# A change to a kernel

A Trainium2 kernel in raw Bass. Each change is traced through the code before it is run; then its result is given, and at the end why.

## The inputs

From the reference program:

~~~python
D_MODEL = 1024
BATCH = 1
SEQ = 256
DEPTH = 2
MEM_LEN = 256
EPS = 1e-6
RW_HEAD = 64
RW_HEADS = D_MODEL // RW_HEAD
RW_DECAY_LORA = 64
RW_AAA_LORA = 64
RW_MV_LORA = 32
RW_GN_EPS = 64e-5
GDN_HEAD = 128
GDN_HEADS = D_MODEL // GDN_HEAD
GDN_CONV = 4
GDN_CHUNK = 64
MLA_HEADS = 8
MLA_HEAD = D_MODEL // MLA_HEADS
MLA_Q_RANK = 256
MLA_KV_RANK = 256
IDX_HEADS = 8
IDX_HEAD = 64
TOPK_MAX = 256
Q_BLOCK = 128
XA_HEADS = 4
XA_HEAD = D_MODEL // XA_HEADS
D_FF = 2816
N_EXPERTS = 8
TOP_K = 2
D_FF_EXPERT = 3584
N_DENSE = (DEPTH + 1) // 2
N_MOE = DEPTH // 2
A_SPLITS = (D_MODEL, D_MODEL, D_MODEL, RW_DECAY_LORA, RW_AAA_LORA)
B_SPLITS = (3 * D_MODEL, GDN_HEADS, GDN_HEADS)
C_SPLITS = (MLA_Q_RANK, MLA_KV_RANK, IDX_HEAD, IDX_HEADS)
A_IN = sum(A_SPLITS)
B_IN = sum(B_SPLITS)
C_IN = sum(C_SPLITS)
G_IN = 3 * D_MODEL
D_IN = A_IN + B_IN + C_IN + G_IN
kernel_name = 'hybrid_rwkv7_gdn_dsa_moe_block'
~~~

The reference program's inputs, by name, type and shape:

~~~text
x: float32 [1, 256, 1024]
mem: float32 [1, 256, 1024]
norm_mix: float32 [2, 1024]
w_in: float32 [2, 1024, 9944]
rw_mu: float32 [2, 3200]
rw_w0: float32 [2, 1024]
rw_w2: float32 [2, 64, 1024]
rw_a0: float32 [2, 1024]
rw_a2: float32 [2, 64, 1024]
rw_k_k: float32 [2, 1024]
rw_k_a: float32 [2, 1024]
rw_r_k: float32 [2, 16, 64]
rw_gn_g: float32 [2, 1024]
rw_gn_b: float32 [2, 1024]
rw_v0: float32 [1, 1024]
rw_v1: float32 [1, 1024, 32]
rw_v2: float32 [1, 32, 1024]
gdn_conv: float32 [2, 4, 3072]
gdn_A_log: float32 [2, 8]
gdn_dt_bias: float32 [2, 8]
gdn_norm_g: float32 [2, 128]
mla_q_norm: float32 [2, 256]
mla_w_uq: float32 [2, 256, 1024]
mla_kv_norm: float32 [2, 256]
mla_w_uk: float32 [2, 256, 8, 128]
mla_w_uv: float32 [2, 256, 8, 128]
idx_w_q: float32 [2, 256, 512]
idx_k_g: float32 [2, 64]
idx_k_b: float32 [2, 64]
w_mix_out: float32 [2, 1024, 1024]
mem_norm: float32 [1024]
norm_xattn: float32 [2, 1024]
xa_w_q: float32 [2, 1024, 1024]
xa_w_kv: float32 [2, 1024, 2048]
xa_w_o: float32 [2, 1024, 1024]
norm_ffn: float32 [2, 1024]
ffn_w_gate: float32 [1, 1024, 2816]
ffn_w_up: float32 [1, 1024, 2816]
ffn_w_down: float32 [1, 2816, 1024]
moe_router: float32 [1, 1024, 8]
moe_w_gate: float32 [1, 8, 1024, 3584]
moe_w_up: float32 [1, 8, 1024, 3584]
moe_w_down: float32 [1, 8, 3584, 1024]
final_norm: float32 [1024]
~~~

## The kernel

This version passes the check below. Parts that the changes do not touch are left out, as marked.

~~~python
import itertools
import math
from contextlib import ExitStack
import numpy as np
import concourse.bass as bass
from concourse import mybir
F32 = mybir.dt.float32
F32R = mybir.dt.float32r
ALU = mybir.AluOpType
ACT = mybir.ActivationFunctionType
AX = mybir.AxisListType
P = 128
D = 1024
T = 256
LAYERS = 2
KT = D // P
# ... lines 17 to 31 left out
SLOT = 2048
MIX_SLOTS = 4
TAPS = 260
# ... lines 35 to 38 left out
A_CHUNKS = 12
# ... lines 40 to 77 left out
SEMS = ("in_dma par_dma mem_dma wl_dma slot0 slot1 slot2 slot3 slot4 slot5 weights_used "
        "dve_step act_step norm_ss norm_ms norm_sd rout_dma norm_xn norm_x0 norm_r norm_T feat_ready feat_half x_new "
        "x_hi x_lo mix_hi mix_lo proj_full proj_evac raw_free gate_sig rkv_ready vlow_full vlow vres_full vres_sig vres_done "
# ... lines 81 to 90 left out
class Counter:
# ... lines 92 to 95 left out
    def inc(self, name):
        self.sent[name] = self.sent.get(name, 0) + 1
        self.latest = name
        return self.sems[name], 1
    def last(self):
        return self.sems[self.latest], self._at(self.latest, self.sent[self.latest])
    def need(self, name, k=1, spare=0, view=None):
        n = self.seen[name, view] = self.seen.get((name, view), 0) + k
        return self._at(name, n - spare) if n > spare else None
    def skip(self, name, k, view=None):
        self.seen[name, view] = self.seen.get((name, view), 0) + k
# ... lines 107 to 115 left out
def build(nc, x, mem, consts, params, w_in, w2, a2, v1, v2, w_uq, w_uk, w_uv, w_qI, w_mix, xa_q, xa_kv, xa_o,
          ff_g, ff_u, ff_d, router, me_g, me_u, me_d, final_norm, v_first, out):
    ctx = ExitStack()
    with ctx:
        def sb(name, shape):
            return ctx.enter_context(nc.sbuf_tensor(name, shape, F32))
        S = {n: ctx.enter_context(nc.semaphore(n)) for n in SEMS}
# ... lines 123 to 128 left out
        RINGF = MIX_SLOTS * SLOT + 27 * TAPS
        ring = sb("ring", [P, RINGF])
# ... lines 131 to 133 left out
        rout = sb("rout", [P, KT, NE])
        rtmp = sb("rtmp", [P, 64])
        small = sb("small", [P, 80])
        yacc = sb("yacc", [P, KT, T])
        MIXF = 28608
        NORM_AT = 16384
        arena = sb("arena", [P, MIXF])
        arena_end = nc.sbuf_base
# ... lines 142 to 148 stand in the diff
            v = buf[:, start:start + math.prod(shape)]
            names = "abcd"[:len(shape)]
            if len(shape) > 1:
                v = v.rearrange(f"p ({' '.join(names)}) -> p {' '.join(names)}", **dict(zip(names, shape)))
            return v
        def area(*shape):
            nonlocal at
            v = view(arena, at, *shape)
            at += math.prod(shape)
            assert at <= MIXF
            return v
        yflat = yacc[:, :, :].rearrange("p a b -> p (a b)")
        xn = view(arena, NORM_AT, TT, D)
        sqj = view(arena, NORM_AT + TT * D, D)
# ... lines 163 to 168 stand in the diff
        gate_rw = tmp[:, 8:16, :]
        lora, vlo = area(T), area(T)
        vf_at = at
        ZR, BKt, Vad, GA, GB, XT = (area(4, 4, P) for _ in range(6))
        vfirst = view(arena, vf_at, KT, T)
        Ym1 = area(4, P)
        def tw(i):
            return tmp[:, 2 * i:2 * i + 2, :]
# ... lines 177 to 180 left out
        X1, BK, VV = view(yflat, 0, 4, P), view(yflat, 512, 8, P), view(yflat, 1536, 4, P)
# ... lines 182 to 185 left out
        gbt = view(arena, 22 * T, TT, 16)
# ... lines 187 to 196 left out
        gVU, gW = area(2, 4, P), view(arena, ab_at, 4, T)
# ... lines 198 to 206 left out
        gt_b = view(arena, inv_at, 10, T)
        kq_b, dec_b = view(arena, ab_at, TT, 2, P), view(arena, ab_at + 512, TT, P)
# ... lines 209 to 222 left out
        wI = view(rtmp, 0, TT, 8)
# ... lines 224 to 237 left out
        def parts(*shape):
            a = area(math.prod(shape)).bitcast(mybir.dt.bfloat16)
            return [view(a, i * math.prod(shape), *shape) for i in range(2)]
# ... lines 241 to 247 left out
        xtok = view(area(2 * D).bitcast(BF16), 0, 2, TT, D)
        pick = view(area(TT * T).bitcast(BF16), 0, 2, TT, T)
        ident_b = area(P // 2).bitcast(BF16)
        gpick, GT = area(TT, T), area(TT, T)
        xg = view(area(2 * KT * T).bitcast(BF16), 0, 2, 2, KT, T)
        sil = view(yflat, 0, 4, 2, T)
        yT = view(arena, NORM_AT, KT, T)
# ... lines 255 to 262 left out
        def b4(ap, n=4):
            return ap.unsqueeze(1).to_broadcast([ap.shape[0], n, ap.shape[1]])
        def bk(i, lo=0, w=512):
            return bank[i][:, lo:lo + w]
        def bk4(i):
            return bank[i][:, :].rearrange("p (a b) -> p a b", a=4)
        def slot_ap(s):
            return ring[:, s * SLOT:(s + 1) * SLOT]
# ... lines 271 to 326 left out
        def col_chunk(w, c0, n=512):
            k = w.shape[0] // P
# ... lines 329 to 398 left out
        def view_of(shape):
            return lambda b: view(ring, b * FFN_SLOT, *shape)
        class Stream:
            def __init__(self):
                self.n, self.last, self.count = 0, {}, [0] * MIX_SLOTS
# ... lines 404 to 448 left out
        def _(sp):
# ... lines 450 to 452 left out
            def load(chunk, slots, rounds=0):
# ... lines 454 to 456 left out
                landed[s] += 16 * sum(1 + (src.shape[-1] < shape[1]) for _, shape, src, _, _ in chunk)
                mix_due.append(landed[s])
                for col, shape, src, p0, np_ in chunk:
                    dst = slot_ap(s)[p0:p0 + np_, col:col + math.prod(shape)].rearrange("p (k n) -> p k n", k=shape[0])
                    sp.dma_start(dst[:, :, 0:src.shape[-1]], src).then_inc(S[f"slot{s}"], 16)
                    if src.shape[-1] < shape[1]:
                        sp.dma_start(dst[:, :, src.shape[-1]:], src).then_inc(S[f"slot{s}"], 16)
            nff = [0]
            def ring_free(l, base):
# ... lines 466 to 469 left out
                elif b < MIX_SLOTS:
# ... lines 471 to 477 left out
            for l in range(LAYERS):
# ... lines 479 to 481 left out
                for i, ch in enumerate(mix_chunks(l)):
# ... lines 483 to 485 left out
                    if not l and i == MIX_SLOTS:
                        sp.dma_start(rout[:, :, :], rows(router)).then_inc(S["rout_dma"], 16)
                    if i == MIX_SLOTS:
# ... lines 489 to 494 left out
                    load(ch, MIX_SLOTS)
                base = nff[0]
                if l == 0:
                    for ch in ffn_chunks(ff_g[0], ff_u[0], ff_d[0], FF):
                        b = ring_free(0, base)
                        for _, shape, src, _, _ in ch:
                            sp.dma_start(view(ring, b * FFN_SLOT, *shape), src).then_inc(S[f"slot{b}"], 16)
            def load_moe(chunks):
                for dst, src in chunks:
                    b = ring_free(1, base)
                    sp.dma_start(dst(b), src).then_inc(S[f"slot{b}"], 16)
# ... lines 506 to 521 left out
        def _(pe):
# ... lines 523 to 526 left out
            def tr(o, i_):
                return tr_(o, i_, C("ident")[0:i_.shape[0], 0:i_.shape[0]])
            held = [False]
            def release(i):
                if owed[0] and not held[0]:
                    i.then_inc(S["weights_used"], owed[0])
                    owed[0] = 0
            def chunk(slots):
                s, _ = pe_s.next(slots)
                pe.wait_ge(S[f"slot{s}"], next(mix_seen))
                return slot_ap(s)
            def unread(n, b):
# ... lines 539 to 551 stand in the diff
                    pe.wait_ge(S["proj_evac"], due)
                return bk(7, 0, 256)
            def side_slots(l):
                first = c.seen["proj_evac", None]
                for n, (b, last) in enumerate(side_banks(l)):
                    c.need("proj_evac", 1)
                    if last is None:
                        pe.wait_ge(S["proj_evac"], first)
# ... lines 560 to 566 left out
            def proj(w, ntiles, src, kt=KT):
                for j in range(ntiles):
                    o = proj_slot()
                    for k in range(kt):
                        m = mm(o, w[:, k, j * P:(j + 1) * P], src[:, k, :], start=k == 0, stop=k == kt - 1)
                        if k == 0:
                            release(m)
                        if k == kt - 1:
                            m.then_inc(S["proj_full"], 1)
            def proj_chunks(n, src):
                for _ in range(n):
                    w = chunk(MIX_SLOTS).rearrange("p (k n) -> p k n", k=KT)
                    proj(w, 2, src)
                    owed[0] += 1
            nsplit = [0]
            def proj_parts(n):
                for _ in range(n):
                    s = pe_s.pos % MIX_SLOTS
                    chunk(MIX_SLOTS)
                    if nsplit[0] % (A_CHUNKS - 1) == 0:
                        pe.wait_ge(S["x_hi"], c.need("x_hi", 2))
# ... lines 588 to 601 stand in the diff
            def proj_tok(w, src, kt, quarters):
                for t in range(TT):
                    for q in range(quarters):
                        o = proj_slot()
                        for k in range(kt):
                            m = mm(o, src[:, k, t * P:(t + 1) * P], w[:, k, q * 256:(q + 1) * 256], start=k == 0, stop=k == kt - 1)
                            if k == 0:
                                release(m)
                            if k == kt - 1:
                                m.then_inc(S["proj_full"], 1)
            def norm(used=True, spare=0):
                unread(spare, 2)
                for t, done in enumerate(("norm_x0", "norm_xn")):
                    pe.wait_ge(S[done], c.need(done))
                    for k in range(KT):
                        m = tr(bk(4 + k // 2, (k % 2) * 256 + t * P, P), xn[:, t, k * P:(k + 1) * P])
                        if not k and not t:
                            release(m)
# ... lines 620 to 624 left out
            def invert(sets, corners=None):
# ... lines 626 to 631 left out
                for i, (nt, xt_, vu, w) in enumerate(sets):
                    for q in range(4):
                        for h, p_ in enumerate(HALF):
                            m = mm(quarter(bk(2 + i), q)[p_], nt[h][:, q, :], C("eye2")[p_], start=not q, stop=True, skip_group_check=True)
                    m.then_inc(S["inv_F"], 1)
                for i, (nt, xt_, vu, w) in enumerate(sets):
# ... lines 638 to 640 left out
                    mm(straight[:, :, 64:P], C("ident"), b4(C("eye2"), 2), start=True, stop=True, skip_group_check=True)
                    for h, p_ in enumerate(HALF):
                        mm(straight[p_, :, 0:64], C("eye2")[p_], nt[h][:, 0:2], start=False, stop=True, skip_group_check=True)
                for i, (nt, xt_, vu, w) in enumerate(sets):
                    _, crossed = inv_halves(i)
                    pe.wait_ge(S["inv_W"], c.need("inv_W"))
                    mm(crossed[:, :, 64:P], C("ident"), b4(C("eye2"), 2), start=False, stop=True, skip_group_check=True)
                    for h, p_ in enumerate(HALF):
                        m = mm(crossed[HALF[1 - h], :, 0:64], C("eye2")[p_], nt[h][:, 2:4], start=False, stop=True, skip_group_check=True)
                    m.then_inc(S["inv_V"], 1)
                for b in range(LEVELS):
                    last = b == LEVELS - 1
                    for i, (nt, xt_, vu, w) in enumerate(sets):
                        pe.wait_ge(S["inv_VU"], c.need("inv_VU"))
                        pe.wait_ge(S["inv_VX"], c.need("inv_VX"))
                        if not last:
                            for q in range(4):
                                for h, p_ in enumerate(HALF):
                                    m = mm(quarter(bk(2 + i), q)[p_], vu[p_, q, 0:64], w[p_, b % 2, 64 * q:64 * q + 64], start=False, stop=True, skip_group_check=True)
# ... lines 660 to 662 left out
                    for i, (nt, xt_, vu, w) in enumerate(sets):
                        if not last:
                            pe.wait_ge(S["inv_W"], c.need("inv_W"))
                        for q in (0, 2, 1, 3):
                            for h, p_ in enumerate(HALF):
                                m = mm(inv_v(i, q, h)[:, f], w[p_, b % 2, 64 * q:64 * q + 64], vu[p_, q, f], start=False, stop=True, skip_group_check=True)
# ... lines 669 to 671 left out
                if corners is not None:
                    for i, (nt, xt_, vu, w) in enumerate(sets):
                        for k in range(4):
                            m = mm(quarter(bk(2 + i), k)[0:64], xt_[0:64, k, 0:64], C("eye2")[0:64], start=not k, stop=True, skip_group_check=True)
                        m.then_inc(S["inv_F"], 1)
                        for k in range(4):
                            m = mm(quarter(bk(4 + i), k)[0:64], gB[64:P, i, 0, k, :], xt_[64:P, k, 64:P], start=not k, stop=True, skip_group_check=True)
                        m.then_inc(S["inv_V"], 1)
                    yield 0
                    for i in range(len(sets)):
                        pe.wait_ge(S["inv_W"], c.need("inv_W"))
                        pe.wait_ge(S["inv_VU"], c.need("inv_VU"))
                        for k in range(4):
                            m = mm(quarter(bk(2 + i), k)[0:64], gB[0:64, i, 0, k, :], gB[0:64, i, 1, k, :], start=not k, stop=True, skip_group_check=True)
# ... lines 686 to 688 left out
            def dense_beside(chunks, slot, step, src=feat):
                for _ in range(chunks):
                    w = chunk(MIX_SLOTS).rearrange("p (k n) -> p k n", k=KT)
                    for j in range(2):
                        o = slot()
                        for k in range(KT):
                            m = mm(o, w[:, k, j * P:(j + 1) * P], src[:, k, :], start=k == 0, stop=k == KT - 1)
                            if k == 0:
                                release(m)
# ... lines 698 to 704 left out
            def values_beside():
                for _ in range(4):
                    w = chunk(MIX_SLOTS).rearrange("p (k n) -> p k n", k=KT)
                    for t in range(TT):
                        o = proj_slot()
                        for k in range(KT):
                            m = mm(o, memf[:, k, t * P:(t + 1) * P], w[:, k, :], start=k == 0, stop=k == KT - 1)
                            if k == 0:
                                release(m)
# ... lines 714 to 718 left out
            def gate_and_latent_beside():
                yield from dense_beside(6, side_slot, 2)
                w = chunk(MIX_SLOTS)
                o = side_slot()
                for k in range(KT):
                    m = mm(o, w[:, k * P:(k + 1) * P], feat[:, k, :], start=k == 0, stop=k == KT - 1)
                    if k == 0:
                        release(m)
# ... lines 727 to 739 left out
            def gdn_beside(l):
# ... lines 741 to 743 left out
                w = chunk(MIX_SLOTS)[:, 0:128].rearrange("p (k n) -> p k n", k=KT)
                slot()
                b = side_banks(l)[24][0]
                for k in range(KT):
                    for h in range(2):
                        m = mm(bk(b, h * T, T)[32 * h:32 * h + 8], w[:, k, 8 * h:8 * h + 8], feat[:, k, :], start=k == 0, stop=k == KT - 1)
                        if h == 0 and k == 0:
                            release(m)
# ... lines 752 to 804 left out
            def rwkv(l):
                side = gdn_beside(l)
                proj_chunks(1, feat)
                if l:
                    proj_parts(A_CHUNKS - 1)
                else:
                    proj_parts(1)
                    norm(False)
                    proj_parts(A_CHUNKS - 2)
                    pe.wait_ge(S["feat_ready"], c.need("feat_ready", 4))
                    pe.wait_ge(S["feat_half"], c.need("feat_half", 4))
                w = chunk(MIX_SLOTS)
# ... lines 817 to 819 left out
                if l:
                    w = chunk(MIX_SLOTS)
                    pe.wait_ge(S["rkv_ready"], c.need("rkv_ready"))
                    for k in range(KT):
                        m = mm(bk(2, 0, T)[0:32], w[:, 32 * k:32 + 32 * k], rkv[:, 16 + k, :], start=k == 0, stop=k == KT - 1)
                        if k == 0:
                            release(m)
# ... lines 827 to 871 left out
            def recur_rw(g):
# ... lines 873 to 875 left out
                def right(q):
                    for i, h in heads:
                        z, k = HALF[h], HALF[1 - h]
                        m = mm(part(2, i, h), (GA, GB)[h][k, i, q, z], Vad[k, i, q, z], start=not i, stop=True, skip_group_check=True)
                    return m
                right(0).then_inc(S["rc_P1"], 1)
                for q in range(RW_CHUNKS):
# ... lines 883 to 885 left out
                    for i, h in heads:
                        z = HALF[h]
                        m = mm(part(3, i, h), XT[z, i, q, z], Rz[z, i, :], start=not i, stop=True, skip_group_check=True)
# ... lines 889 to 893 left out
                    if more:
                        for i, h in heads:
                            z = HALF[h]
                            m = mm(part(4, i, h), BKt[:, i, q, z], Vad[:, i, q, z], start=not i, stop=True, skip_group_check=True)
# ... lines 898 to 900 left out
                    for i, h in heads:
                        z, r = HALF[h], HALF[1 - h]
                        m = mm(part(5, i, h), Vad[:, i, q, z], (GA, GB)[h][:, i, q, r], start=not i, stop=True, skip_group_check=True)
                    if q:
                        for i, h in heads:
                            z, r = HALF[h], HALF[1 - h]
                            m = mm(part(5, i, h), St[z, i, :], ZR[z, i, q, r], start=False, stop=True, skip_group_check=True)
                    m.then_inc(S["rc_P2"], 1)
                    if more:
                        pe.wait_ge(S["rc_Sn"], c.need("rc_Sn"))
                        for i, h in heads:
                            z = HALF[h]
                            m = mm(part(2, i, h), ZR[z, i, q + 1, z], Sst[(q + 1) % 2][z, i, :], start=False, stop=True, skip_group_check=True)
# ... lines 914 to 1068 left out
            def mla(l, keys):
# ... lines 1070 to 1088 left out
                w = chunk(MIX_SLOTS)
                proj_tok(w.rearrange("p (k n) -> p k n", k=2), cqk[:, 2:4], 2, 4)
                owed[0] += 1
                w = chunk(MIX_SLOTS)
# ... lines 1093 to 1106 left out
            def to_residual(src, merging=False):
                for i in range(4):
                    h, half = i // 2, i % 2
                    w = chunk(MIX_SLOTS).rearrange("p (k n) -> p k n", k=4)
                    for t in range(TT):
                        for k in range(4):
# ... lines 1113 to 1116 left out
                            if k == 0:
                                release(m)
# ... lines 1119 to 1129 left out
            def weights_of(*shape):
# ... lines 1131 to 1133 left out
                return [view(w_parts[b][i], 0, *shape) for i in range(2)]
            def ffn(steps):
                for f in range(steps):
                    wg = weights_of(KT, 2 * P)
                    wu = weights_of(KT, 2 * P)
                    for j in range(2):
                        b = ngu[0] % 4
                        ngu[0] += 1
                        due = c.need("act_t", 1, spare=4, view="bank")
                        if due is not None:
                            pe.wait_ge(S["act_t"], due)
                        for col, w in ((0, wg), (T, wu)):
                            for n, (wi, xi) in enumerate(PASSES):
                                for k in range(KT):
# ... lines 1148 to 1150 left out
                                    m = mm(bk(b, col, T), w[wi][:, k, j * P:(j + 1) * P], feat_parts[xi][:, k, :],
# ... lines 1152 to 1159 left out
                    for j in range(2):
                        pe.wait_ge(S["act_t"], c.need("act_t"))
                        for t in range(TT):
                            for h in range(2):
                                for n, (wi, xi) in enumerate(PASSES):
                                    m = mm(bk(4 + 2 * t + h), act_parts[xi][:, nact[0] % 4, t * P:(t + 1) * P],
                                           wd[wi][:, j, h * 512:(h + 1) * 512],
# ... lines 1167 to 1210 left out
            def moe():
                busy = [None]
                width = [pe.shape_register(e) for e in range(2)]
                counts = [pe.value_load(widths[0:1, e:e + 1], min_val=LEAST, max_val=T) for e in range(NE)]
                def part_of(*shape):
# ... lines 1216 to 1218 left out
                    return [view(w_parts[b][i], 0, *shape) for i in range(2)]
                def up(n, phase):
                    e = n // STEPS
                    w = part_of(4, FE_STEP), part_of(4, FE_STEP)
                    for p in range(2):
# ... lines 1224 to 1231 left out
                        for j in range(2):
                            o = bk(fill_ % 3, j * T, T).shape_from_register(width[e % 2])
                            col = (2 * p + j) * P
                            for i, (wi, xi) in enumerate(PASSES):
                                for k in range(KT):
                                    m = mm(o, w[k // 4][wi][:, k % 4, col:col + P], xg[:, e % 2, xi, k, :].shape_from_register(width[e % 2]),
                                           start=i == 0 and k == 0, stop=i == 2 and k == KT - 1)
                        m.then_inc(S["mo_used"], 1)
                def down(n, h):
# ... lines 1241 to 1246 left out
                    for d in range(KT):
                        o = bk(3 + d // 2, (d % 2) * T, T).shape_from_register(width[e % 2])
                        for j in range(2):
                            for i, (wi, xi) in enumerate(PASSES):
                                m = mm(o, w[wi][:, j, d * P:(d + 1) * P],
                                       act_parts[xi][:, 2 * (pair % 4) + j, :].shape_from_register(width[e % 2]),
                                       start=f == 0 and h == 0 and j == 0 and i == 0 and d % 2 == 0,
                                       stop=f == STEPS - 1 and h == 1 and j == 1 and i == 2 and d % 2 == 1, skip_group_check=True)
# ... lines 1255 to 1295 left out
                for n in range(NE * STEPS):
                    if n % STEPS == 0:
                        e = n // STEPS
                        pe.move_shape([width[e % 2]], [[(1, counts[e])]])
# ... lines 1300 to 1368 left out
        def _(act):
            c = Counter(S)
            sc = nc.scalar
            def norm(src, gain, l, dst, x_new=(0, 0)):
                norm_scale(src, dst is None, x_new)
                if dst is not None:
                    norm_gain(gain, l, dst)
# ... lines 1376 to 1402 left out
            def norm_gain(gain, l, dst):
                for k in range(KT // 2):
# ... lines 1405 to 1407 left out
                    sc.activation(dst[:, k, :], bk(4 + k // 2, (k % 2) * 256, T), ACT.Copy, scale=pc(l, gain, k)).then_inc(*c.inc("feat_ready"))
                c.skip("norm_T", 2)
            nproj = [0]
            def side_evac(dst, src, **kw):
                act.wait_ge(S["proj_full"], c.need("proj_full"))
                act.wait_ge(*c.last())
                sc.activation(dst, src, ACT.Copy, **kw).then_inc(*c.inc("proj_evac"))
            def evac(dst, f=ACT.Copy, **kw):
                n = nproj[0] % 2
# ... lines 1417 to 1423 stand in the diff
                    if h:
                        act.wait_ge(S["feat_half"], c.need("feat_half", 4))
                    act.wait_ge(*c.last())
                    sc.activation(x_hi[:, 4 * h:4 * h + 4, :], feat[:, 4 * h:4 * h + 4, :], ACT.Copy).then_inc(*c.inc("x_hi"))
            def mix_high(l, n):
                act.wait_ge(S[f"slot{n % MIX_SLOTS}"], mix_due[l * len(list(mix_chunks(0))) + n])
                act.wait_ge(*c.last())
                sc.activation(mix_hi[n % 3][:, :], slot_ap(n % MIX_SLOTS), ACT.Copy).then_inc(*c.inc("mix_hi"))
# ... lines 1432 to 1461 left out
            def values_beside():
                for n in range(8):
                    i, t = n // 2, n % 2
                    yield
                    evac(vt_x[:, t, i * 256:(i + 1) * 256])
                    yield
            def side_gates(dst, units, banks=(7,) * KT):
                for j in range(KT):
                    for _ in range(units - 1):
                        yield
                    side_evac(dst[:, j, :], bk(banks[j], 0, T))
# ... lines 1473 to 1487 left out
            def gates(dst):
                for i in range(2):
                    act.wait_ge(*c.last())
                    sc.activation(dst[:, 4 * i:4 * i + 4, :], dst[:, 4 * i:4 * i + 4, :], ACT.Sigmoid).then_inc(*c.inc("gate_sig"))
            def front_rw(l, cp):
# ... lines 1493 to 1498 left out
                def turned(dst):
                    act.wait_ge(S["rw_tr"], c.need("rw_tr"))
                    act.wait_ge(*c.last())
                    sc.activation(dst, bk4(6), ACT.Copy).then_inc(*c.inc("rw_tm"))
# ... lines 1503 to 1547 left out
                for q in range(RW_CHUNKS):
                    yield
                    act.wait_ge(S["rc_P2"], c.need("rc_P2"))
                    act.wait_ge(*c.last())
                    sc.activation(branch[:, 4 * g:4 * g + 4, 64 * q:64 * q + 64], bk(5, 0, T).rearrange("p (a b) -> p a b", a=4), ACT.Copy).then_inc(*c.inc("rc_Of"))
                    yield
            def rwkv(l):
                for n in range(25):
# ... lines 1556 to 1562 stand in the diff
                        norm_gain("mem_norm", 0, memf)
                        c.skip("feat_half", 4)
                act.wait_ge(S["raw_free"], c.need("raw_free", 0))
                side = gdn_beside(l)
                if l == 0:
                    sc.dma_start(v_first.rearrange("p (a b) -> p a b", a=KT), rkv[:, 16:24, :]).then_inc(S["mem_dma"], 16)
                act.wait_ge(*c.last())
                sc.activation(lora[0:64, :], lora[0:64, :], ACT.Tanh).then_inc(*c.inc("rkv_ready"))
# ... lines 1571 to 1706 left out
            def keys_beside():
                for n in range(KT):
                    yield
                    evac(kf_x[:, n, :])
# ... lines 1711 to 1765 left out
            def mla(l, keys):
# ... lines 1767 to 1775 left out
                for n in range(8):
                    evac(qf[:, n, :], scale=P ** -0.5)
                for n in range(8):
                    evac(kf[:, n, :])
                for n in range(8):
                    evac(vt[:, n // 4, (n % 4) * 256:(n % 4 + 1) * 256])
                for n in range(4):
                    evac(qI[:, n, :])
# ... lines 1784 to 1791 left out
                for n in range(8):
                    evac(gate_ml[:, n, :])
# ... lines 1794 to 1796 left out
            def xattn(l):
                for n in range(8):
                    evac(qf[:, n, :], scale=256 ** -0.5)
# ... lines 1800 to 1802 left out
            def high_part():
# ... lines 1804 to 1810 left out
                sc.activation(w_parts[b][0], ring[:, b * FFN_SLOT:(b + 1) * FFN_SLOT], ACT.Copy).then_inc(*c.inc("w_hi"))
# ... lines 1812 to 1822 left out
            def moe():
                made = [2]
                def hi():
# ... lines 1826 to 1831 left out
                    sc.activation(w_parts[b][0], ring[:, b * FFN_SLOT:(b + 1) * FFN_SLOT], ACT.Copy).then_inc(S["w_hi"], 1)
# ... lines 1833 to 1941 left out
        def _(dve):
# ... lines 1943 to 1946 left out
            def norm(src, gain=None, l=0, dst=None):
                norm_scale(src)
                norm_gain(gain, l, dst)
# ... lines 1950 to 1955 left out
            def scale_last(t):
                dve.wait_ge(S["norm_ss"], c.need("norm_ss"))
                v.tensor_scalar(small[:, 2 + t:3 + t], small[:, t:t + 1], 1.0 / D, EPS, ALU.mult, ALU.add).then_inc(*c.inc("norm_ms"))
# ... lines 1959 to 1962 left out
            def norm_scale(src):
                dve.wait_ge(S["norm_ss"], c.need("norm_ss", 2))
                v.tensor_scalar(small[:, 2:4], small[:, 0:2], 1.0 / D, EPS, ALU.mult, ALU.add).then_inc(*c.inc("norm_ms"))
# ... lines 1966 to 1971 left out
            def norm_gain(gain, l, dst):
                c.skip("norm_T", 2)
                for k in range(KT // 2, KT):
                    if k % 2 == 0:
                        dve.wait_ge(S["norm_T"], c.need("norm_T"))
                    v.tensor_scalar(dst[:, k, :], bk(4 + k // 2, (k % 2) * 256, T), pc(l, gain, k), None, ALU.mult).then_inc(*c.inc("feat_half"))
                    dve.wait_ge(*c.last())
            def x_low():
                for h in range(2):
                    dve.wait_ge(S["x_hi"], c.need("x_hi"))
                    k = slice(4 * h, 4 * h + 4)
                    v.tensor_tensor(x_lo[:, k, :], feat[:, k, :], x_hi[:, k, :].bitcast(F32), ALU.subtract).then_inc(*c.inc("x_lo"))
                    dve.wait_ge(*c.last())
            def mix_low(n):
                dve.wait_ge(S["mix_hi"], c.need("mix_hi"))
                v.tensor_tensor(mix_lo[n % MIX_SLOTS][:, :], slot_ap(n % MIX_SLOTS), mix_hi[n % 3][:, :].bitcast(F32), ALU.subtract).then_inc(*c.inc("mix_lo"))
# ... lines 1988 to 1991 left out
            def convs(l):
                for n in range(24):
                    dst = qkv[:, n, 0:T]
                    dve.wait_ge(S["proj_evac"], c.need("proj_evac"))
                    v.tensor_scalar(dst, qkv[:, n + 1, 0:T], pc(l, "conv", n), None, ALU.mult).then_inc(*c.inc("dve_step"))
                    dve.wait_ge(*c.last())
                    for i in range(1, 4):
                        if i == 2:
                            yield
                        v.scalar_tensor_tensor(dst, qkv[:, n + 1, i:i + T], pc(l, "conv", 24 * i + n), dst,
                                                 ALU.mult, ALU.add).then_inc(*c.inc("raw_free" if i == 3 else "dve_step"))
                        dve.wait_ge(*c.last())
                    yield
            def gated(g, first):
                c.skip("proj_evac", KT)
                for i in range(2):
                    t = slice(4 * i, 4 * i + 4)
                    dve.wait_ge(S["gate_sig"], c.need("gate_sig"))
                    v.tensor_tensor(yacc[:, t, :] if first else branch[:, t, :], g[:, t, :], branch[:, t, :], ALU.mult).then_inc(*c.inc("dve_step"))
                    dve.wait_ge(*c.last())
                    if not first:
                        v.tensor_tensor(yacc[:, t, :], yacc[:, t, :], branch[:, t, :], ALU.add).then_inc(*c.inc("dve_step"))
# ... lines 2014 to 2045 left out
            def front_rw(l, cp):
# ... lines 2047 to 2056 left out
                for p in range(2):
                    v.tensor_scalar(bon[:, p, :], icl[:, p, :], -1.0, pc(l, "k_a", j + p), ALU.add, ALU.mult).then_inc(*c.inc("dve_step"))
                    dve.wait_ge(*c.last())
                v.scalar_tensor_tensor(kx, bon, 1.0, k_, ALU.add, ALU.mult).then_inc(*c.inc("dve_step"))
# ... lines 2061 to 2065 left out
                v.tensor_tensor_scan(cum.rearrange("p a b -> p (a b)"), C("cumask"), sig.rearrange("p a b -> p (a b)"), 0.0, ALU.mult, ALU.add).then_inc(*c.inc("dve_step"))
# ... lines 2067 to 2071 left out
                v.tensor_tensor(k_, bank[0][:, :].rearrange("p (a b) -> p a b", a=2), v_, ALU.mult).then_inc(*c.inc("dve_step"))
                dve.wait_ge(*c.last())
                dve.wait_ge(S["rw_sqrt"], c.need("rw_sqrt"))
                v.tensor_tensor(kk, kk, nrm, ALU.mult).then_inc(*c.inc("dve_step"))
                dve.wait_ge(*c.last())
                v.tensor_tensor(icl, kk, icl, ALU.mult).then_inc(*c.inc("dve_step"))
# ... lines 2078 to 2084 left out
                    v.tensor_tensor(BK[p_, :, za], split(icl, p_), split(cum, p_), ALU.mult).then_inc(*c.inc("dve_step"))
                    dve.wait_ge(*c.last())
                    v.tensor_tensor(BK[p_, :, zb], split(kx, p_), split(cum, p_), ALU.mult).then_inc(*c.inc("dve_step"))
# ... lines 2088 to 2095 left out
                    v.tensor_copy(wc[:, s + p, :], dec_[:, p, 63:T:64]).then_inc(*c.inc("dve_step"))
# ... lines 2097 to 2102 left out
                    dve.wait_ge(*c.last())
                    v.tensor_tensor(GB[:, s + p], bk4(1), b4(C("maskGB")), ALU.mult).then_inc(*c.inc("rw_N"))
                    dve.wait_ge(*c.last())
                    yield
                    yield
            def rwkv(l):
                pad_raw()
# ... lines 2110 to 2115 stand in the diff
                    dve.wait_ge(*c.last())
                    if n % 2 and n // 2 + 3 < A_CHUNKS:
                        mix_low(n // 2 + 3)
                    if not l and n == 3:
                        norm_gain("mem_norm", 0, memf)
                for p_, o_ in (HALF, HALF[::-1]):
                    v.memset(XT[p_, :, :, o_], 0.0).then_inc(*c.inc("dve_step"))
                    dve.wait_ge(*c.last())
                if l:
                    dve.wait_ge(S["mem_dma"], 48)
                    for j in range(KT):
                        d = tmp[:, 2 + j % 2, :]
                        v.tensor_tensor(d, vfirst[:, j, :], rkv[:, 16 + j, :], ALU.subtract).then_inc(*c.inc("dve_step"))
                        dve.wait_ge(*c.last())
                        dve.wait_ge(S["vres_sig"], c.need("vres_sig"))
                        v.tensor_tensor(d, d, tmp[:, j % 2, :], ALU.mult).then_inc(*c.inc("dve_step"))
                        dve.wait_ge(*c.last())
                        v.tensor_tensor(rkv[:, 16 + j, :], rkv[:, 16 + j, :], d, ALU.add).then_inc(*c.inc("vres_done"))
# ... lines 2134 to 2153 left out
                for i in range(4):
                    o, m = branch[:, 2 * i:2 * i + 2, :], tmp[:, 2 * i:2 * i + 2, :]
                    dve.wait_ge(S["gn_m"], c.need("gn_m"))
                    v.scalar_tensor_tensor(o, b2(GN_BANK[i]), -1.0 / 64, o, ALU.mult, ALU.add).then_inc(*c.inc("dve_step"))
# ... lines 2158 to 2160 left out
                for i in range(4):
                    dve.wait_ge(S["gn_m"], c.need("gn_m"))
                    v.tensor_scalar(tmp[:, 2 * i:2 * i + 2, :], b2(GN_BANK[i]), 1.0 / 64, GN_EPS, ALU.mult, ALU.add).then_inc(*c.inc("gn_var"))
                    dve.wait_ge(*c.last())
                for i in range(4):
                    o = branch[:, 2 * i:2 * i + 2, :]
                    dve.wait_ge(S["gn_sd"], c.need("gn_sd"))
                    v.tensor_tensor(o, o, tmp[:, 2 * i:2 * i + 2, :], ALU.mult).then_inc(*c.inc("dve_step"))
                    dve.wait_ge(*c.last())
                    for j in (2 * i, 2 * i + 1):
                        v.tensor_scalar(branch[:, j, :], branch[:, j, :], pc(l, "gn_g", j), pc(l, "gn_b", j), ALU.mult, ALU.add).then_inc(*c.inc("dve_step"))
                        dve.wait_ge(*c.last())
                    v.tensor_tensor(o, o, rkv[:, 8 + 2 * i:10 + 2 * i, :], ALU.add).then_inc(*c.inc("gn_y" if i == 3 else "dve_step"))
                    dve.wait_ge(*c.last())
                dve.wait_ge(S["gd_abs"], c.need("gd_abs"))
                v.tensor_tensor(ab[0:8, 2, :], ab[0:8, 2, :], ab[0:8, 3, :], ALU.add).then_inc(*c.inc("dve_step"))
                dve.wait_ge(*c.last())
                v.tensor_scalar(ab[0:8, 2, :], ab[0:8, 2, :], small[0:8, 8:9], -1.0, ALU.mult, ALU.mult).then_inc(*c.inc("dve_step"))
                dve.wait_ge(*c.last())
                for t in range(TT):
                    s = slice(t * P, t * P + P)
                    v.tensor_tensor_scan(g8[0:8, s], C("ones")[0:8, :], ab[0:8, 2, s], 0.0, ALU.mult, ALU.add).then_inc(*c.inc("gd_g" if t else "dve_step"))
                    dve.wait_ge(*c.last())
                gated(gate_rw, True)
            def recur_rw(g):
# ... lines 2186 to 2191 left out
                for q in range(RW_CHUNKS):
# ... lines 2193 to 2197 left out
                    if q < RW_CHUNKS - 1:
                        dve.wait_ge(S["rc_S"], c.need("rc_S"))
                        if q:
                            v.tensor_tensor(Stmp, q4(4), Sst[q % 2], ALU.add).then_inc(*c.inc("dve_step"))
# ... lines 2202 to 2207 left out
            def front_gd(l, heads, bufs):
                t2 = lambda ap: ap.rearrange("p (a b) -> p a b", a=2)
                gt, kq, dec, (b_bc, b_ss, b_kk, b_tr) = bufs
                for h in heads:
# ... lines 2212 to 2214 left out
                        v.tensor_scalar(dec[:, t, :], bk(b_bc, t * P, P), gbt[:, t, h:h + 1], 0.0, ALU.subtract, ALU.min).then_inc(*c.inc("dve_step"))
                        dve.wait_ge(*c.last())
                    v.tensor_scalar(small[:, 24 + h:25 + h], gbt[:, 0, h:h + 1], -1.0, bk(b_bc, P - 1, 1), ALU.mult, ALU.add).then_inc(*c.inc("gd_dif"))
# ... lines 2218 to 2222 left out
                    v.tensor_tensor(gt[:, 3, :], k_, gt[:, 7, :], ALU.mult).then_inc(*c.inc("dve_step"))
                    dve.wait_ge(*c.last())
                    v.scalar_tensor_tensor(kq[:, :, 1, :], t2(q_), P ** -0.5, t2(gt[:, 6, :]), ALU.mult, ALU.mult).then_inc(*c.inc("dve_step"))
# ... lines 2226 to 2238 left out
                v.tensor_copy(gbt, bk(4, 0, 32).rearrange("p (a b) -> p a b", a=2)).then_inc(*c.inc("dve_step"))
# ... lines 2240 to 2252 left out
            def head_norm(l, pairs):
                t2 = lambda ap: ap.rearrange("p (a b) -> p a b", a=2)
                dve.wait_ge(S["gr_Of"], c.need("gr_Of", 2))
                for i in pairs:
# ... lines 2257 to 2261 left out
                    v.tensor_scalar(gt[:, 2:4, :], t2(bk(2)), 1.0 / P, EPS, ALU.mult, ALU.add).then_inc(*c.inc("gt_ms"))
# ... lines 2263 to 2275 left out
                        v.tensor_tensor(gR, src, bk4(0), ALU.subtract).then_inc(*c.inc("dve_step"))
# ... lines 2277 to 2292 left out
            def attention(heads, masked, merge):
                neg = negm.rearrange("p a b -> p (a b)")
                def largest(h):
                    dve.wait_ge(S["at_L"], c.need("at_L"))
                    if masked:
                        v.tensor_tensor(Lm[:, h % 2, :], bk(2 + h % 2), neg, ALU.add).then_inc(*c.inc("dve_step"))
# ... lines 2299 to 2339 left out
            def mla(l):
# ... lines 2341 to 2344 left out
                v.scalar_tensor_tensor(kI, bk(3, 0, T), -1.0 / 64, kI, ALU.mult, ALU.add).then_inc(*c.inc("dve_step"))
# ... lines 2346 to 2349 left out
                v.tensor_scalar(mt[:, 4, :], bk(3, T, T), 1.0 / 64, EPS, ALU.mult, ALU.add).then_inc(*c.inc("ml_ms"))
                dve.wait_ge(*c.last())
                v.tensor_scalar(mt[:, 0:2, :], bk(2).rearrange("p (a b) -> p a b", a=2), 1.0 / 256, EPS,
                                  ALU.mult, ALU.add).then_inc(*c.inc("ml_ms"))
# ... lines 2354 to 2359 left out
                v.tensor_scalar(kI, kI, pc(l, "kI_b"), None, ALU.add).then_inc(*c.inc("kI_n"))
# ... lines 2361 to 2370 left out
                for n in range(16):
# ... lines 2372 to 2377 left out
                    else:
                        v.scalar_tensor_tensor(score[:, qt, :], rl[n % 4], w_, score[:, qt, :], ALU.mult, ALU.add).then_inc(*c.inc("ix_free"))
                        dve.wait_ge(*c.last())
                v.tensor_tensor(score, score, C("fill").rearrange("p (a b) -> p a b", a=2), ALU.add).then_inc(*c.inc("dve_step"))
# ... lines 2382 to 2388 left out
                v.tensor_scalar(negm, score, (FILL + TAKEN) / 2, -1.0, ALU.is_le, ALU.add).then_inc(*c.inc("dve_step"))
                dve.wait_ge(*c.last())
                v.scalar_tensor_tensor(negm, negm, 1e30, C("fill").rearrange("p (a b) -> p a b", a=2), ALU.mult, ALU.add).then_inc(*c.inc("dve_step"))
# ... lines 2392 to 2395 left out
                def merge(h):
                    dve.wait_ge(S["at_Of"], c.need("at_Of"))
                    v.tensor_tensor(gate_ml[:, h, :], gate_ml[:, h, :], branch[:, h, :], ALU.mult).then_inc(*c.inc("dve_step"))
                    dve.wait_ge(*c.last())
                    v.tensor_tensor(yacc[:, h, :], yacc[:, h, :], gate_ml[:, h, :], ALU.add).then_inc(*c.inc("merged"))
                    dve.wait_ge(*c.last())
                attention(8, True, merge)
            def residual():
                for h in range(2):
                    for t in range(TT):
                        dve.wait_ge(S["mix_full"], c.need("mix_full"))
                        o = xt[:, t, h * 512:(h + 1) * 512]
                        v.tensor_tensor(o, bk(4 + 2 * h + t), o, ALU.add).then_inc(*c.inc("x_new"))
# ... lines 2409 to 2411 left out
            def low_part():
# ... lines 2413 to 2415 left out
                v.tensor_tensor(w_parts[b][1], ring[:, b * FFN_SLOT:(b + 1) * FFN_SLOT], w_parts[b][0], ALU.subtract
                                ).then_inc(*c.inc("w_lo"))
            def ffn(steps, e=None, more=False):
# ... lines 2419 to 2434 left out
                for t in range(TT):
                    for h in range(2):
                        o = xt[:, t, h * 512:(h + 1) * 512]
                        if e is None:
                            v.tensor_tensor(o, bk(4 + 2 * t + h), o, ALU.add).then_inc(*c.inc("x_new"))
                        else:
                            v.scalar_tensor_tensor(o, bk(4 + 2 * t + h), gates[:, t, bass.ds(e, 1)], o, ALU.mult, ALU.add
                                                   ).then_inc(*c.inc("x_new"))
                dve.wait_ge(*c.last())
            def route():
# ... lines 2445 to 2447 left out
                v.tensor_copy(lg, bk(3, 0, 16).rearrange("p (a b) -> p a b", a=2)).then_inc(*c.inc("dve_step"))
                dve.wait_ge(*c.last())
                def first_max(src, m, s):
                    v.tensor_reduce(m, src, AX.X, ALU.max).then_inc(*c.inc("dve_step"))
                    dve.wait_ge(*c.last())
                    v.tensor_tensor(s, src, m.unsqueeze(2).to_broadcast([P, TT, NE]), ALU.is_equal).then_inc(*c.inc("dve_step"))
                    dve.wait_ge(*c.last())
                    for t in range(TT):
                        v.tensor_tensor_scan(cum[:, t, :], C("ones")[:, 0:NE], s[:, t, :], 0.0, ALU.mult, ALU.add).then_inc(*c.inc("dve_step"))
                        dve.wait_ge(*c.last())
                    v.scalar_tensor_tensor(s, cum, 1.0, s, ALU.is_equal, ALU.mult).then_inc(*c.inc("dve_step"))
# ... lines 2459 to 2461 left out
                v.scalar_tensor_tensor(l2, s1, -1e30, lg, ALU.mult, ALU.add).then_inc(*c.inc("dve_step"))
# ... lines 2463 to 2465 left out
                v.tensor_tensor(mk, s1, s2, ALU.add).then_inc(*c.inc("mo_m"))
# ... lines 2467 to 2472 left out
                v.tensor_scalar(p2, e2, 1.0, None, ALU.add).then_inc(*c.inc("dve_step"))
# ... lines 2474 to 2476 left out
                v.tensor_tensor(p2, e2, p1, ALU.mult).then_inc(*c.inc("dve_step"))
                dve.wait_ge(*c.last())
                v.tensor_tensor(s1, s1, p1.unsqueeze(2).to_broadcast([P, TT, NE]), ALU.mult).then_inc(*c.inc("dve_step"))
                dve.wait_ge(*c.last())
                v.tensor_tensor(s2, s2, p2.unsqueeze(2).to_broadcast([P, TT, NE]), ALU.mult).then_inc(*c.inc("dve_step"))
                dve.wait_ge(*c.last())
                v.tensor_tensor(gates[:, :, :], s1, s2, ALU.add).then_inc(*c.inc("dve_step"))
# ... lines 2484 to 2499 left out
            def moe():
# ... lines 2501 to 2511 left out
                def scattered(e, r, o=7):
# ... lines 2513 to 2515 left out
                    v.tensor_tensor(x_, bk(o), x_, ALU.add).then_inc(S["mo_x"], 1)
# ... lines 2517 to 2642 left out
~~~

## The check

Each version is built for the chip and then run in the instruction-level simulator with its race detector on. The run must end, and the outputs must be finite and agree with the reference within bounds. A version can fail by a data race, a semaphore race, a deadlock, NaN or inf, wrong values, a read of memory that it has not written, or a refusal by the build. The simulator fills memory that was never written with NaN and refuses most reads of bytes that still belong to an earlier tile. The race detector takes semaphore waits and drains, with what follows from them, as order. Queue order serves between TensorE's matmuls and transposes, except in the row-tile case below; on another engine it does not order a compute instruction's write after an earlier compute instruction's read, whatever the distance. It also counts as data races, when nothing orders them, two engines on one PSUM bank and 32-partition quadrant, reads included; two matmuls from different row tiles of one tiling mode into one bank and quadrant; and two Pool instructions in which different Q7 cores both read or both write the same 16 partitions, the cores being counted from each operand's start partition. A wait on an engine's compute instruction covers its earlier compute instructions. Most reads of SBUF or PSUM bytes last written under another tensor's name are refused, padding included.

## Change 1, to the kernel above

~~~diff
--- before.py
+++ after.py
@@ -142,7 +142,8 @@
         at = 0
         def rounded(name, start):
             return nc.alloc_sbuf_tensor_at(name, [P, SLOT], F32R, offset=arena_end - 4 * (MIXF - start))
-        x_hi, x_lo = (rounded(n, start).rearrange("p (a b) -> p a b", a=KT) for n, start in (("x_hi", 23552), ("x_lo", 26560)))
+        x_both = nc.alloc_sbuf_tensor_at("x_both", [P, 2 * SLOT], F32R, offset=arena_end - 4 * (MIXF - 24512))[:, :].rearrange("p (a b) -> p a b", a=KT)
+        x_hi, x_lo = x_both[:, :, 0:T], x_both[:, :, T:2 * T]
         mix_hi = [rounded(f"mix_hi{i}", start) for i, start in enumerate((19456, 21504, 12800))]
         mix_lo = [nc.alloc_sbuf_tensor_at(f"mix_lo{i}", [P, SLOT], F32R, offset=ring_end - 4 * (RINGF - i * SLOT)) for i in range(MIX_SLOTS)]
         def view(buf, start, *shape):
@@ -163,6 +164,7 @@
         rkv = area(24, T)
         qkv = view(ring, MIX_SLOTS * SLOT, 27, TAPS)
         raw = qkv[:, 0:4]
+        raw_parts = view(arena, 24 * T, 4, 2 * T)
         branch = rkv[:, 0:KT, :]
         BASE = at
         tmp = area(16, T)
@@ -539,13 +541,13 @@
                 for _ in range(n):
                     mm(bk(b), C("ident"), C("cumask"), start=True, stop=True)
             nproj, side_first = [0], [0]
-            def proj_slot():
+            def proj_slot(width=T):
                 n = nproj[0] % 2
                 nproj[0] += 1
                 due = c.need("proj_evac", 1, spare=2)
                 if due is not None:
                     pe.wait_ge(S["proj_evac"], due)
-                return bk(n, 0, 256)
+                return bk(n, 0, width)
             def side_slot():
                 due = c.need("proj_evac", 1, spare=1)
                 if due is not None:
@@ -588,14 +590,17 @@
                     pe.wait_ge(S["mix_lo"], c.need("mix_lo"))
                     w = [a[:, :].rearrange("p (k n) -> p k n", k=KT) for a in (mix_hi[(1 + nsplit[0] % (A_CHUNKS - 1)) % 3], mix_lo[s])]
                     for j in range(2):
-                        o = proj_slot()
-                        for i, (wi, xi) in enumerate(((0, 0), (1, 0), (0, 1))):
-                            if i == 2 and not j and nsplit[0] % (A_CHUNKS - 1) == 0:
-                                pe.wait_ge(S["x_lo"], c.need("x_lo", 2))
-                            for k in range(KT):
-                                m = mm(o, w[wi][:, k, j * P:(j + 1) * P], (x_hi, x_lo)[xi][:, k, :], start=i == 0 and k == 0, stop=i == 2 and k == KT - 1)
-                                if i == 0 and k == 0:
-                                    release(m)
+                        o = proj_slot(2 * T)
+                        if not j and nsplit[0] % (A_CHUNKS - 1) == 0:
+                            pe.wait_ge(S["x_lo"], c.need("x_lo", 2))
+                        for k in range(KT):
+                            if k == KT - 1:
+                                mm(o[:, 0:T], w[1][:, k, j * P:(j + 1) * P], x_hi[:, k, :], start=False, stop=False, skip_group_check=True)
+                            m = mm(o, w[0][:, k, j * P:(j + 1) * P], x_both[:, k, :], start=k == 0, stop=k == KT - 1, skip_group_check=True)
+                            if k == 0:
+                                release(m)
+                            if k < KT - 1:
+                                mm(o[:, 0:T], w[1][:, k, j * P:(j + 1) * P], x_hi[:, k, :], start=False, stop=False, skip_group_check=True)
                         m.then_inc(S["proj_full"], 1)
                     nsplit[0] += 1
                     owed[0] += 1
@@ -1417,7 +1422,7 @@
                 nproj[0] += 1
                 act.wait_ge(S["proj_full"], c.need("proj_full"))
                 act.wait_ge(*c.last())
-                sc.activation(dst, bk(n, 0, 256) if dst.shape[-1] != 8 else
+                sc.activation(dst, bk(n, 0, dst.shape[-1]) if dst.shape[-1] != 8 else
                   bk(n, 0, 16).rearrange("p (a b) -> p a b", a=2), f, **kw).then_inc(*c.inc("proj_evac"))
             def x_high():
                 for h in range(2):
@@ -1556,7 +1561,7 @@
                     due = c.need("raw_free", 1, spare=4)
                     if due is not None:
                         act.wait_ge(S["raw_free"], due)
-                    evac(raw[:, n % 4, 3:259])
+                    evac(raw_parts[:, n % 4, :] if 2 <= n < 24 else raw[:, n % 4, 3:259])
                     if n % 2 and n // 2 + 3 < A_CHUNKS:
                         mix_high(l, n // 2 + 3)
                     if not l and n == 3:
@@ -2110,6 +2115,9 @@
                 for n in range(25):
                     dst = rkv[:, n, :] if n < 24 else lora
                     dve.wait_ge(S["proj_evac"], c.need("proj_evac"))
+                    if 2 <= n < 24:
+                        v.tensor_tensor(raw[:, n % 4, 3:259], raw_parts[:, n % 4, 0:T], raw_parts[:, n % 4, T:2 * T], ALU.add).then_inc(*c.inc("dve_step"))
+                        dve.wait_ge(*c.last())
                     v.tensor_tensor(dst, raw[:, n % 4, 2:258], raw[:, n % 4, 3:259], ALU.subtract).then_inc(*c.inc("dve_step"))
                     dve.wait_ge(*c.last())
                     v.scalar_tensor_tensor(dst, dst, pc(l, "mu", n), raw[:, n % 4, 3:259], ALU.mult, ALU.add).then_inc(*c.inc("raw_free"))
~~~

### Trace

1. The hunks, in order.
   - Allocation: `x_hi` and `x_lo` become the two 256-column halves of each k row of `x_both`, [P, 8, 512] F32R at arena float 24512.
   - `raw_parts`: a new arena view at float 24*T, shape 4 x 512.
   - `proj_slot`: gains a width, 256 by default.
   - `proj_parts`: 8 full-width matmuls plus 8 low-weight matmuls per tile. The `x_lo` wait moves ahead of the tile.
   - `evac`: reads as many PSUM columns as `dst` has.
   - ACT `rwkv`: trips 2 to 23 evacuate to `raw_parts`.
   - DVE `rwkv`: those trips first add the two halves into `raw[:, n % 4, 3:259]`.

2. Placement of `x_both`. It takes 4096 floats, 24512 to 28608, which is exactly MIXF. The printed areas run as follows: `rkv` 0 to 6144, `tmp` to 10240, `lora` and `vlo` to 10752, six 2048-float areas to 23040, `Ym1` to 23552. `mix_hi` takes 19456 to 21504, 21504 to 23552 and 12800 to 14848. Nothing printed there crosses 24512. Before the change the pair covered 23552 to 25600 and 26560 to 28608, so 25600 to 26560 is newly overwritten. The starts of the names in that strip depend on omitted lines, so nothing printed shows a value living there during the projections.

3. Who writes `x_both` before its first read? ACT writes `x_hi[:, 4h:4h+4, :]` and DVE writes `x_lo[:, k, :]`, both through F32R views of the one name. For the first split tile PE waits `x_hi` for 2 and then `x_lo` for 2, before any full-width read. Each k row of 512 is then complete. Rows step by 512 inside dim 1 and partitions stay in dim 0, so the operands are legal. The DVE subtraction reads `x_hi[:, k, :].bitcast(F32)`, same-size elements with unit inner step.

4. Can the earlier `x_lo` wait deadlock? Previously eight high matmuls, with their `release`, ran first. Now the release of chunk 0 waits for `x_lo`. The DVE loop body contains no `x_low`, so that call precedes the loop. It needs `x_hi` from ACT, whose printed loop also has no `x_high`. Chunks 0 to 3 occupy separate ring slots. Chunk 4 is the first of the layer that needs chunk 0 released, and its conversion is `mix_high(l, 4)` at n = 3. `x_lo` does not depend on that release, so no cycle forms in the printed lines.

5. Arithmetic of a tile. At k = 0, `w[0]` times `x_both[:, 0, :]` has start=True and writes 512 columns. Low weights times `x_hi` then add to columns 0 to 255. Trips 1 to 6 repeat this without start. At k = 7 the low matmul comes first and the full one stops the group. Columns 0 to 255 hold wh·xh + wl·xh, and 256 to 511 hold wh·xl. These are the same three products as before. The Trainium skill's PSUM page says `first_mm` clears the bits of the whole bank and later matmuls add where bits are set. The single start precedes every partial sum, so none is lost. 512 fp32 is exactly one 2 KiB bank, and the moving operand is at its 512 limit.

6. Completion and reuse of banks. `m` after the k loop is the full matmul at k = 7, issued last, because the low matmul is not assigned to `m`. The skill's TensorE page says matmuls complete in program order, so `proj_full` covers the low one as well. `proj_slot` alternates banks 0 and 1. Tile n waits for `proj_evac` of tile n-2, whose activation reads all 512 columns. Tile 2 reuses bank 0 after evacuation 0, tile 3 reuses bank 1 after evacuation 1, and tile 23 after 21. The added columns stay in the already guarded banks. Norm transposes use banks 4 to 7.

7. Counting the tiles. `proj_chunks(1, feat)` gives n = 0 and 1. Split chunks number A_CHUNKS - 1 = 11, giving 22 tiles, n = 2 to 23. The lora tile is n = 24. The condition `2 <= n < 24` on ACT and DVE matches exactly. In layer 0, `proj_parts(1)`, norm, `proj_parts(10)` keeps the same numbering.

8. Width of `evac` elsewhere. `kf_x`, `qf`, `kf`, `qI` and `gate_ml` rows are T wide, `vt` and `vt_x` slices are 256, and `raw[:, n % 4, 3:259]` is 256. The 8-wide case keeps its branch. Printed calls are unchanged apart from the 512-wide `raw_parts` row.

9. `raw_parts` occupies 6144 to 8192, which is `tmp[:, 0:8, :]`. Does anything use it during these trips? `rkv` ends at 6144, `gbt` lies at 5632 and below 6144, `xn` and `sqj` are at 16384 to 19456, and `vfirst` starts at 10752. Later writers of `tmp`: ACT waits `raw_free` with k = 0, and seen is 25 by then, so it waits for all 25 DVE trips. DVE's own writes follow in order with `c.last()` waits. The memory norm reads `xn`, and its scaling is already before the loop. Where its source tokens stand is in omitted lines.

10. Reuse inside the four `raw_parts` rows. ACT writes row n % 4 after `raw_free` reaches n-3. At n = 6 it needs 3, which is trips 0 to 2 finished, and row 2 was last read in trip 2. At n = 23 it needs 20, which is trip 19 done. DVE reads after `proj_evac` n+1. Write and read are ordered both ways.

11. `raw` rows now have two writers. DVE writes row 2 at n = 2. Its next rewrite at n = 6 follows its own final read through `c.last()`. Row 0 was written by ACT at n = 0 and DVE rewrites it at n = 4, after waiting for later evacuations. ACT rewrites row 0 at n = 24 after `raw_free` 21, which follows DVE's trip 20. The add is followed by a wait before the subtraction reads columns 2:258, and padding column 2 is untouched. In layer 1 `pad_raw` already makes DVE write these rows first.

12. `mix_hi` and `mix_lo` reuse. `mix_high(l, 4)` overwrites `mix_hi[1]` after evacuation 3, hence after chunk 1's last matmul. `mix_lo` for chunk 4 is in slot 0, gated through the reload after `weights_used`. The reorder leaves no matmul of a chunk after its signal. The `x_both` bytes are last read by tile 23, and trip 24 comes after that.

13. Weighing it up. No certain fault appears. The residual risk is the strip 25600 to 26560 and the early use of `tmp[:, 0:8, :]`, whose other users are partly unprinted. The riskiest new access is PE's 512-wide read of `x_both`, closed by `pe.wait_ge(S["x_lo"], c.need("x_lo", 2))` together with the `x_hi` wait. For `raw_parts`, the `raw_free` wait with spare=4 closes the reuse. The forecast is that the version passes.

Verdict before the run: it passes the check (chance of passing: 84 in 100).

### Result

The version passed the check. It also gave the right result on a Trainium2 chip.

## Why change 1 passed

A near version failed with a data race:

~~~text
RaceCondition: Single-core race (core 0)
WRITE(ring) without proper synchronization with prior op WRITE(ring) which is DVE instruction #16, but this WRITE is only synchronized with DVE instructions through #13.
Prior Instruction I-33715 : DVE Memset wait:S[mix_lo]>=2 out=[dt.float32@ring_set+8192:[[15212, 128], [260, 25], [1, 3]]] mode=Const constant=0  update:S[dve_step]++1
Current Instruction I-28516 : ACT Activation wait:S[mix_hi]>=3 out=[dt.float32@ring_set+10256:[[15212, 128], [1, 512]]] in=[dt.float32@bank0_set:[[512, 128], [1, 512]], 0, 1, 0] func=ActivationFunctionType.Copy  update:S[proj_evac]++1
~~~

From that version to this one:

~~~diff
--- before.py
+++ after.py
@@ -165,5 +165,5 @@
         qkv = view(ring, MIX_SLOTS * SLOT, 27, TAPS)
         raw = qkv[:, 0:4]
-        raw_parts = view(ring, MIX_SLOTS * SLOT + 4 * TAPS, 4, 2 * T)
+        raw_parts = view(arena, 24 * T, 4, 2 * T)
         branch = rkv[:, 0:KT, :]
         BASE = at
@@ -595,8 +595,11 @@
                             pe.wait_ge(S["x_lo"], c.need("x_lo", 2))
                         for k in range(KT):
-                            m = mm(o, w[0][:, k, j * P:(j + 1) * P], x_both[:, k, :], start=k == 0, stop=False)
+                            if k == KT - 1:
+                                mm(o[:, 0:T], w[1][:, k, j * P:(j + 1) * P], x_hi[:, k, :], start=False, stop=False, skip_group_check=True)
+                            m = mm(o, w[0][:, k, j * P:(j + 1) * P], x_both[:, k, :], start=k == 0, stop=k == KT - 1, skip_group_check=True)
                             if k == 0:
                                 release(m)
-                            m = mm(o[:, 0:T], w[1][:, k, j * P:(j + 1) * P], x_hi[:, k, :], start=False, stop=k == KT - 1, skip_group_check=True)
+                            if k < KT - 1:
+                                mm(o[:, 0:T], w[1][:, k, j * P:(j + 1) * P], x_hi[:, k, :], start=False, stop=False, skip_group_check=True)
                         m.then_inc(S["proj_full"], 1)
                     nsplit[0] += 1
~~~

The easiest place to break was ACT's early write to `raw_parts`. The passing version has `raw_parts = view(arena, 24 * T, 4, 2 * T)`, floats 6144 to 8192 of `arena`, while the pad clear goes to `ring`.

In the near version the view began at ring float 8192 + 4·260 = 9232. Row 2 therefore began at 9232 + 2·512 = 10256, exactly the ACT write of I-28516. The DVE Memset I-33715 covers 25 rows from 8192 with step 260, three floats each. Its row 8 starts at 10272, inside ACT's 10256 to 10768. ACT was synchronised with DVE through #13 only, and the memset is #16. The message's rule decides: two writes to the same bytes need synchronisation.

The kernel before the change let ACT write these rows early too, but `raw[:, n % 4, 3:259]` misses the three pad columns, so no bytes were shared. The passing version keeps ACT off the pads: trips 2 to 23 land in `arena`, and DVE, which also clears the pads, writes their sum at `3:259`. Reuse of the four part rows is held by `c.need("raw_free", 1, spare=4)`, and DVE's read by its `proj_evac` wait.

The trace in hindsight. The forecast was right. Steps 9 and 10 carried it: `raw_parts` occupies 6144 to 8192 of `arena`, and the `raw_free` wait guards its reuse. Neither step names the pad memset that made the placement critical.

Step 4 is false in "Previously eight high matmuls, with their `release`, ran first": the old `i == 0` and `i == 1` passes put sixteen matmuls before the `x_lo` wait. Its conclusion survives. Step 6 is too wide in "whose activation reads all 512 columns": tiles 2 and 3 wait for evacuations 0 and 1, which read 256 columns, all that those tiles wrote. Step 11 names `pad_raw` for layer 1 only, as if it came before ACT's writes. The printed call runs in both layers, and the message shows an ACT write that was not ordered after the clear.

Step 4 inferred where `x_low` is called, and steps 2 and 9 left users of 25600 to 26560 and of early `tmp` to omitted lines. The check's pass settles these for the simulator, and the separate chip run gave the right result.

To carry over. When a staging buffer is moved or added beside padded rows, compare its whole range with the strided pad clear, and check whether its writer on another engine waits for that clear or shares no bytes with it.
